# A change to a kernel

A Trainium2 kernel in raw Bass. Each change is traced through the code before it is run; then its result is given, and at the end why.

## The inputs

From the reference program:

~~~python
D_MODEL = 1024
BATCH = 1
SEQ = 256
DEPTH = 2
EPS = 1e-6
D_FF = 2816
CONV_WIDTH = 4
D_RG = D_MODEL // 2
RG_BLOCKS = 8
RG_C = 8.0
ML_HEADS = 4
D_ML = D_MODEL // 2
ML_HEAD_DIM = D_ML // ML_HEADS
ML_CHUNK = 128
D_AB_IN = 2 * D_RG + 4 * D_ML + 2 * ML_HEADS
NSA_HEADS = 16
NSA_GROUPS = 4
NSA_HEAD_DIM = 64
NSA_KV = NSA_GROUPS * NSA_HEAD_DIM
NSA_WIDTH = NSA_HEADS * NSA_HEAD_DIM
CMP_BLOCK = 32
CMP_STRIDE = 16
CMP_HIDDEN = 256
SEL_BLOCK = 64
SEL_TOPN = 8
WINDOW = 256
NSA_QBLOCK = 64
NSA_BRANCHES = 3
D_NSA_IN = NSA_WIDTH + 6 * NSA_KV + NSA_BRANCHES * NSA_HEADS
FORCED_SCORE = 1e6
N_EVEN = (DEPTH + 1) // 2
N_ODD = DEPTH // 2
DEPTH_2 = 1
CTX_LEN = 256
GRID_W = 64
POOL_WINDOWS = (2, 4, 8, 16)
POOL_WIDTH = D_MODEL // 2
POOL_GROUP = POOL_WIDTH // len(POOL_WINDOWS)
RET_HEADS = 4
RET_DK = 128
RET_DV = 256
RET_CHUNK = 128
ROPE_BASE = 10000.0
QK_WIDTH = RET_HEADS * RET_DK
V_WIDTH = RET_HEADS * RET_DV
OFF_POOL = 0
OFF_Q = OFF_POOL + POOL_WIDTH
def setup_inputs(seed=0):
    out = dict(first_inputs(seed))
    for name, value in second_inputs(seed + 1).items():
        if name != "x":
            out[name + "_2"] = value
    return out
def setup_inputs(seed=0):
    import zlib
    import numpy as np
    out = dict(_drawn_inputs(seed))
    spreads = {}
    factors = {'rg_b_r': 27.541,
     'rg_b_i': 8.0,
     'ml_conv_b': 5.144,
     'ml_b_i': 64.0,
     'nsa_pe_k': 8.0,
     'nsa_k_b1': 39.263,
     'nsa_v_b1': 7.943,
     'nsa_b_gate': 4.309,
     'norm_mix_g_2': 7.103,
     'norm_ffn_g_2': 36.376,
     'pool_scale_2': 3.134,
     'ret_norm_g_2': 24.036,
     'final_g_2': 7.757}
    for name, (base, spread) in spreads.items():
        noise = np.random.default_rng([zlib.crc32(name.encode()), seed]).standard_normal(out[name].shape)
        drawn = base * np.exp(spread * noise) if base else spread * noise
        out[name] = __import__('jax').numpy.asarray(drawn.astype(out[name].dtype))
    for name, factor in factors.items():
        out[name] = (out[name] * factor).astype(out[name].dtype)
    return out
~~~

## The kernel

This version passes the check below. Parts that the changes do not touch are left out, as marked.

~~~python
import concourse.bass as bass
from concourse import mybir
import numpy as np
from contextlib import ExitStack
F32 = mybir.dt.float32
F32R = mybir.dt.float32r
F16 = mybir.dt.float16
U32 = mybir.dt.uint32
ALU = mybir.AluOpType
ACT = mybir.ActivationFunctionType
AX = mybir.AxisListType
P = 128
T = 256
# ... lines 14 to 23 left out
CONV = 4
# ... lines 25 to 27 left out
N_CMP = (T - CMP_BLOCK) // CMP_STRIDE + 1
# ... lines 29 to 53 left out
        self.sem, self.base = sem, 0
    def at(self, n):
        return self.sem, n + self.base
class Chain:
    def __init__(self, eng, signal):
        self.eng, self.counter = eng, signal
    def __call__(self, ins):
        self.counter.base += 1
        ins.then_inc(self.counter.sem, 1)
# ... lines 63 to 65 left out
        self.nc, self.tag, self.at, self.end = nc, tag, start, end
# ... lines 67 to 78 left out
class Modulation:
    def __init__(self, kernel):
        self.k = kernel
        self.at = kernel.ring_end + 80384
# ... lines 83 to 88 left out
        self.rows, self.spill = work("rows", 2 * D), work("spill", D)
        self.late = [Arena(kernel.nc, f"modlate{kb}", kernel.ring_end + 1024 * kb, kernel.ring_end + 1024 * (kb + 4))("w", D)
                     for kb in (52, 65, 69, 73)]
        self.late_rows = Arena(kernel.nc, "modlaterows", kernel.ring_end + 48 * 1024, kernel.ring_end + 52 * 1024)("rows", D)
# ... lines 93 to 100 left out
    def cond_rows(self, part):
        return self.late_rows if part == "2B" else self.rows
    def load_rows(self, sp, part):
        rows = self.cond_rows(part)
        if COLUMNS[part][0]:
            sp.wait_ge(*self.summed.at(self.sums(COLUMNS[part][0])))
        sp.dma_start(rows, self.k.dram["cond_rows"][:, 0:rows.shape[1]].partition_broadcast(P).rearrange("p a d -> p (a d)")
                     ).then_inc(self.rows_here.sem, 16)
    def make_rows(self, act, part):
        at = list(COLUMNS).index(part) + 1
# ... lines 111 to 118 left out
    def column(self, dve, n, part):
        rows = self.cond_rows(part)
# ... lines 121 to 123 left out
        for s in range(2 if n < BOTH else 1):
            self.k.nc.vector.tensor_tensor_reduce(self.spill if n < BOTH and s == 0 else self.place(n), self.place(n),
                                                  rows[:, s * D:(s + 1) * D], 1.0, 0.0, ALU.mult, ALU.add,
# ... lines 127 to 152 left out
class Context:
    def __init__(self, kernel):
# ... lines 155 to 158 left out
        self.rows = work("in", TT * D).rearrange("p (t d) -> p t d", t=TT)
# ... lines 160 to 162 left out
        work.at = kernel.ring_end + 80 * 1024
# ... lines 164 to 173 left out
    def sync(self, sp):
        sp.wait_ge(*self.k.added.at(KD))
        sp.dma_start(self.rows, self.k.dram["ctx"].rearrange("(t p) d -> p t d", p=P)).then_inc(self.here.sem, 16)
# ... lines 177 to 181 left out
    def scalar_rows(self, act):
        s_ = self.k.nc.scalar
        act.wait_ge(*self.here.at(16 * 7))
        for t in range(TT):
            s_.activation(self.scaled_rows[:, t, :], self.rows[:, t, :], ACT.Square, accum_out=self.ss[:, t:t + 1]
# ... lines 187 to 190 left out
        s_.activation(self.scaled_rows[:, 1, :], self.rows[:, 1, :], ACT.Copy, scale=self.ss[:, 1:2]).then_inc(self.scaled.sem, 1)
    def vector_rows(self, dve):
# ... lines 193 to 206 left out
        v_.tensor_scalar(self.scaled_rows[:, 0, :], self.rows[:, 0, :], self.ss[:, 0:1], None, ALU.mult).then_inc(self.scaled.sem, 1)
# ... lines 208 to 239 left out
class Kernel:
# ... lines 241 to 267 left out
        self.first, self.tiles = 0, 0
# ... lines 269 to 308 left out
    def counters(self, *names):
        return [self.counter(n) for n in names]
# ... lines 311 to 313 left out
        at = (n - N_TILES + 4) % RAW * TILE
        return self.raw[:, at:at + TILE]
    def parts(self, n):
        at = (self.highs(n) - (N_TILES - len(WHOLE)) + 1) % SPLIT * TILE
# ... lines 318 to 345 left out
    def make_high(self, act, n, loop=0):
# ... lines 347 to 352 left out
        cut = slice(0, self.width(n))
        self.nc.scalar.activation(self.parts(n)[0][:, cut], self.raw_slot(n)[:, cut], ACT.Copy).then_inc(self.high_done.sem, 1)
    def make_lows(self, pool, used_end):
        end = min(used_end + SPLIT, self.first + self.tiles)
        def low(n, loop=0):
# ... lines 358 to 366 left out
            for at, done in ((0, self.low_begun), (middle, self.low_done)):
                cut = slice(at, at + middle)
# ... lines 369 to 464 left out
    def banked_squares_act(self, act, sq):
        act.wait_ge(*self.xlow.at(KD))
        for b in range(KD // 2):
            ins = self.nc.scalar.activation(sq[:, 2 * b:2 * b + 2, :], self.banked(b), ACT.Square)
        ins.then_inc(self.squared.sem, 1)
# ... lines 470 to 516 left out
    def cols_product(self, pe, g0, tile, actT, kn, b0, ready=None, done=None, banks=None):
        done = done or self.product_done
        for i in range(kn // 2):
# ... lines 520 to 522 left out
            for j in range(KD):
                if banks and i == j % 2 == 0:
                    pe.wait_ge(*banks(j // 2))
                for kk in range(2):
                    at = kk * D + j * P
                    last = self.mm(self.psum[b0 + j // 2][:, (j % 2) * T:(j % 2 + 1) * T],
                                   self.cut(w, slice(None), slice(at, at + P)), self.cut(actT, slice(None), 2 * i + kk),
# ... lines 530 to 535 left out
    def start(self):
        nc, ps = self.nc, self.psum
# ... lines 538 to 544 left out
        def _(sp):
# ... lines 546 to 550 left out
            for k in range(4):
                at = slice(k * 512, (k + 1) * 512)
# ... lines 553 to 580 left out
    def ffn(self, g0, gain, part, beside=None, skip=0, early=None):
        nc, ps = self.nc, self.psum
# ... lines 583 to 599 left out
        columns = lambda i: COLUMNS[part][each * (i - i0):each * (i - i0 + 1)] if i >= i0 else ()
# ... lines 601 to 604 left out
        bank = lambda i, up: ps[2 * (i % 2) + up]
# ... lines 606 to 631 left out
        def _(pe):
            def gate_up(i, second, loop):
# ... lines 634 to 638 left out
                for k in range(4):
# ... lines 640 to 651 left out
                    for c in range(4):
                        at = slice(k * 512 + c * P, k * 512 + (c + 1) * P)
# ... lines 654 to 656 left out
            def down(i, loop, start, stop):
# ... lines 658 to 661 left out
                for j in range(KD):
                    for f in range(2):
                        at = slice(f * D + j * P, f * D + (j + 1) * P)
# ... lines 665 to 694 left out
        def _(act):
            if first:
                for b in range(2):
                    self.spread_act(act, gain, (2 * b, 2 * b + 1))
                    for k in (2 * b, 2 * b + 1):
                        act.wait_ge(*(self.first_in[k] if k < 3 else self.loaded[0]).at(16))
                        at = slice(k * 512, (k + 1) * 512)
# ... lines 702 to 704 left out
                for i in (1, 2):
                    act.wait_ge(*self.loaded[i].at(16))
                    for k in range(4):
                        at = slice(k * 512, (k + 1) * 512)
# ... lines 709 to 746 left out
        def _(dve):
            if first:
                high, low = self.parts(g0)
                for b in range(2):
                    self.sum_dve(dve, b)
                    self.low_dve(dve, b, gain)
                    for k in (2 * b, 2 * b + 1):
                        at = slice(k * 512, (k + 1) * 512)
# ... lines 755 to 763 left out
                for i in (1, 2):
                    high, low = self.parts(g0 + i)
                    for k in range(4):
                        at = slice(k * 512, (k + 1) * 512)
# ... lines 768 to 820 left out
    def mm(self, out, lhsT, rhs, start, stop):
        if isinstance(lhsT, (tuple, list)):
            ins = self.product(out, lhsT, rhs, start, stop)
        else:
            ins = self.nc.tensor.matmul(out, lhsT, rhs, start=start, stop=stop)
        if self.owed:
            self.owed -= 1
            ins.then_inc(self.released.sem, 1)
        return ins
# ... lines 830 to 834 left out
    def settle(self, ins):
        if self.owed:
            self.owed -= 1
            ins.then_inc(self.released.sem, 1)
    def stationary_cols(self, out, w, c, actT, fresh=None, rest=None):
        for k in range(KD):
# ... lines 841 to 844 left out
            last = self.mm(out, self.cut(w, slice(None), slice(k * 256 + c * P, k * 256 + (c + 1) * P)),
                           self.cut(actT, slice(None), k), k == 0, k == KD - 1)
        return last
    def moving_cols(self, pe, outs, g0, tile, actT, done, last_use=True, fresh=None, between=None):
        for k in range(KD):
# ... lines 850 to 853 left out
            w = self.cut(self.ring_tile(pe, g0, tile + k // 4, k % 4 < 2), slice(None), slice((k % 4) * 512, (k % 4 + 1) * 512))
            for t in range(TT):
                last = self.mm(outs[t], self.cut(actT, slice(None), k, slice(t * P, (t + 1) * P)), w, k == 0, k == KD - 1)
# ... lines 857 to 860 left out
    def rows_product(self, pe, g0, tile, actT, kn, banks, done):
        for k in range(kn):
            w = self.ring_tile(pe, g0, tile + k // 2)
            for t in range(TT):
                for half in range(2):
                    at = (k % 2) * D + half * 512
                    last = self.mm(self.psum[banks[2 * t + half]][:, :],
                                   self.cut(actT, slice(None), k, slice(t * P, (t + 1) * P)),
                                   self.cut(w, slice(None), slice(at, at + 512)), k == 0, k == kn - 1)
# ... lines 870 to 922 left out
    def ab(self):
        nc, ps, G = self.nc, self.psum, G_AB
# ... lines 925 to 935 left out
        work.at = self.constants_end
# ... lines 937 to 952 left out
        def over(name, at, n, parts=P, dt=F32):
# ... lines 954 to 966 left out
        done, freed, tapped, conv, z, ifs, rows, silus, gelu = self.counters(
# ... lines 968 to 977 left out
        bank = lambda n: ps[BANK[n]]
# ... lines 979 to 1002 left out
        def _(pe):
# ... lines 1004 to 1011 left out
            def rows_half(n, half, between={}):
# ... lines 1013 to 1015 left out
                for k in range(4 * half, 4 * half + 4):
# ... lines 1017 to 1019 left out
                    for t in range(TT):
                        last = self.mm(bank(n + t)[:, :], self.cut(self.xT, slice(None), k, slice(t * P, (t + 1) * P)),
                                       self.cut(w, slice(None), slice((k % 4) * 512, (k % 4 + 1) * 512)), k == 0, k == KD - 1)
# ... lines 1023 to 1035 left out
            def out_tile(i):
                w = self.ring_tile(pe, G, AB_OUT[i])
                for j in range(KD):
                    for kk in range(2):
                        at = kk * D + j * P
                        k = 2 * i + kk
                        last = self.mm(ps[4 + j // 2][:, (j % 2) * T:(j % 2 + 1) * T], self.cut(w, slice(None), slice(at, at + P)),
# ... lines 1043 to 1052 left out
            for k in range(KD):
                last = self.mm(ps[5][0:36, 0:T], self.cut(wif_parts, slice(None), k), self.cut(self.xT, slice(None), k),
# ... lines 1055 to 1070 left out
            for p in range(4):
# ... lines 1072 to 1074 left out
                for i in range(2):
                    c = 2 * (p % 2) + i
                    last = self.mm(ps[GB[p]][:, i * T:(i + 1) * T], self.cut(w, slice(None), slice((4 * (p // 2) + c) * P,
                                   (4 * (p // 2) + c + 1) * P)), self.cut(xc_parts, slice(None), c), True, True)
# ... lines 1079 to 1132 left out
        def _(act):
# ... lines 1134 to 1148 left out
            for n, row in enumerate((ir, fr)):
                act.wait_ge(*rows.at(n + 1))
# ... lines 1151 to 1167 left out
            for p in range(4):
                act.wait_ge(*gates.at(p + 1))
                for i in range(2):
                    c = 2 * (p % 2) + i
                    ins = s_.activation((r, ig)[p // 2][:, c, :], pair(p)[:, i, :], ACT.Sigmoid, bias=cols[:, p // 2, c:c + 1])
                ins.then_inc(sig.sem, 1)
# ... lines 1174 to 1238 left out
        def _(dve):
# ... lines 1240 to 1250 left out
            def convolve(n):
# ... lines 1252 to 1254 left out
                for j in range(1, CONV):
                    ins = v_.scalar_tensor_tensor(acc if j < CONV - 1 else dst, src[:, j:j + T], taps[:, n, j:j + 1], acc,
                                                  ALU.mult, ALU.add)
                    if j < CONV - 1:
                        link(ins)
                ins.then_inc(conv.sem, 1)
# ... lines 1261 to 1269 left out
            for n, row in enumerate((ir, fr)):
                at = 32 * n
                v_.tensor_tensor(row, ps[5][at:at + 4, 0:T], self.R[at:at + 4, :], ALU.mult).then_inc(rows.sem, 1)
# ... lines 1273 to 1304 left out
            for b in range(2):
                ins = v_.scalar_tensor_tensor(u[:, 2 * b:2 * b + 2, :], u[:, 2 * b:2 * b + 2, :], 1.0, tanh[b],
                                              ALU.add, ALU.mult)
            ins.then_inc(u2.sem, 1)
# ... lines 1309 to 1330 left out
            link(v_.reciprocal(rcP, dnP))
            dve.wait_ge(*hsq.at(8))
            link(v_.tensor_tensor(ssP, rcP, ss, ALU.mult))
            link(v_.tensor_copy(rc, rcP))
            v_.tensor_tensor(ssP, ssP, rc, ALU.mult).then_inc(n1.sem, 1)
            dve.wait_ge(*ydone.at(2))
            v_.tensor_tensor(yA[1], r, yA[0].bitcast(F32), ALU.subtract).then_inc(ydone.sem, 1)
            dve.wait_ge(*n2.at(1))
            link(v_.reciprocal(rt, rt))
            v_.tensor_tensor(rt, rcP, rt, ALU.mult).then_inc(comb.sem, 1)
            dve.wait_ge(*comb.at(1))
            dve.wait_ge(*omade.at(2))
            for t in (1, 0):
                for h in range(4):
                    ins = v_.scalar_tensor_tensor(xs[:, t, h * P:(h + 1) * P], bank(18 + t)[:, h * P:(h + 1) * P],
                                                  rt[:, 4 * t + h:4 * t + h + 1], Hn[:, t, h, 0:128], ALU.mult, ALU.mult)
                ins.then_inc(n3.sem, 1)
            for c in range(4):
                dve.wait_ge(*yhigh.at(2 * (c // 2) + 2))
                v_.scalar_tensor_tensor(yB[1][:, 4 + c, :], ps[c // 2][:, (c % 2) * T:(c % 2 + 1) * T],
                                        cols[:, 3, c:c + 1], yB[0][:, 4 + c, :].bitcast(F32), ALU.mult, ALU.subtract
                                        ).then_inc(ylow.sem, 1)
        self.end_update()
        self.end_sums()
        self.update, self.closing = ("one", 4, None), G + AB_OUT[3]
    def nsa_constants(self):
        work = Arena(self.nc, "nsac", self.ring_end + 20 * 1024, self.keep)
        w2, pe_, b1, gw, gb, causal, cm, blocks = (
            work(name, n) for name, n in (("w2", 384), ("pe", 32), ("b1", 4), ("gw", 384), ("gb", 48), ("causal", 384),
                                          ("cm", 32), ("blocks", 8)))
        self.nsa_small = (w2.rearrange("p (k n) -> p k n", k=2), pe_, b1, gw.rearrange("p (k n) -> p k n", k=KD), gb, causal,
                          cm.rearrange("p (t n) -> p t n", t=TT), blocks, self.counter("nsa_small"))
        self.nsa_small_end = work.at
    def load_nsa_constants(self, sp):
        w2, pe_, b1, gw, gb, causal, cm, blocks, small = self.nsa_small
        for dst, name in ((pe_, "nsa_pe"), (gw.rearrange("p k n -> p (k n)"), "nsa_gw"),
                          (w2.rearrange("p k n -> p (k n)"), "nsa_w2"), (b1, "nsa_b1"), (causal[:, 0:P], "nsa_causal"),
                          (causal[:, T:], "nsa_causal"), (cm.rearrange("p t n -> p (t n)"), "nsa_cmp"),
                          (blocks, "nsa_blocks")):
            sp.dma_start(dst, self.dram[name]).then_inc(small.sem, 16)
        sp.dma_start(gb, self.dram["nsa_gb"].partition_broadcast(P).rearrange("p a d -> p (a d)")).then_inc(small.sem, 16)
    def nsa(self):
        nc, ps, G = self.nc, self.psum, G_NSA
        v_, s_ = nc.vector, nc.scalar
        self.begin_stage()
        SC = NSA_DH ** -0.5
        w2, pe_, b1, gw, gb, causal, cm, blocks, small = self.nsa_small
        work = self.arena("nsa")
        sq = work("sq", KD * T).rearrange("p (k t) -> p k t", k=KD)
        qT = work("qT", 8 * T).rearrange("p (c t) -> p c t", c=8)
        kT = [work(f"kT{i}", 2 * T).rearrange("p (c t) -> p c t", c=2) for i in range(2)]
        work.at = self.nsa_small_end
        cneg = work("cneg", 32).rearrange("p (t n) -> p t n", t=TT)
        grow = work("grow", T, parts=48)
        X = [work(f"cmpX{i}", 2 * T).rearrange("p (g u) -> p g u", g=4) for i in range(2)]
        XP = [[work(f"cmpX{i}{n}", (64 + m) * 8).rearrange("p (w j) -> p w j", j=8) for m, n in enumerate(("first", "second"))]
              for i in range(2)]
        vv = work("vv", TT * 512).rearrange("p (t n) -> p t n", t=TT)
        gates = work("gates", TT * 48).rearrange("p (t h b) -> p t h b", t=TT, b=3)
        hrow = work("hrow", 256)
        hid = [work(f"hid{i}", 2 * 64).rearrange("p (c g n) -> p c g n", c=2, g=4) for i in range(2)]
        hidR = work("hidR", 4 * P).rearrange("p (a c r n) -> p a c r n", a=2, c=2, r=4)
        kbd = work("kbd", 64).rearrange("p (a b n) -> p a b n", a=2, b=2)
        Vbd = work("Vbd", 2 * 512).rearrange("p (a h d) -> p a h d", a=2, h=8)
        Sc = work("Sc", TT * 256).rearrange("p (t h n) -> p t h n", t=TT, h=16)
        cs = work("cs", 96)
        cPT = work("cPT", 512).rearrange("p (a t) -> p a t", a=2)
        SB = [work(f"SB{i}", 768).rearrange("p (b n) -> p b n", b=2) for i in range(4)]
        PT = [work(f"PT{i}", 768).rearrange("p (b n) -> p b n", b=2) for i in range(2)]
        nm = [work(f"nm{i}", 4) for i in range(4)]
        sums = [work(f"sums{i}", 4) for i in range(4)]
        coef = [work(f"coef{i}", 4) for i in range(4)]
        gw_parts = tuple(work(f"gw{n}", 384, dt=F32R).rearrange("p (k n) -> p k n", k=KD) for n in ("high", "low"))
        grows, gturn, done, fd, z, gsplit, gsum, gated, turned_r, made_r, vdone, vready = self.counters(
            "nsa_gate_rows", "nsa_gates_turned", "nsa_done", "nsa_freed", "nsa_zero", "nsa_gw", "nsa_gates", "nsa_gates_ready",
            "nsa_root_turned", "nsa_root_column", "nsa_v", "nsa_v_ready")
        hdone, hrows, hturn, hready, c2, kready, c4, vbd, cscore, cexp, cpt, cpte, mxs, csum, repl = self.counters(
            "cm_hidden", "cm_rows", "cm_rows_turned", "cm_gelu", "cm_k2", "cm_k", "cm_R", "cm_vbd",
            "cm_scores", "cm_exp", "cm_turned", "cm_PT", "cm_max", "cm_scaled", "cm_repl")
        (sscaled,) = self.counters("at_scaled_dve")
        sco, masked, sexp, scoef, sscale, stn, spa, spd, spv, ohigh, olow = self.counters(
            "at_scores", "at_masked", "at_exp", "at_coef", "at_scaled", "at_turned", "at_PT_act", "at_PT_dve", "at_values",
            "at_o_high", "at_o_low")
        positions, = self.counters("nsa_positions")
        gain = self.gains[:, 4, :]
        TILE_OF = [0, 1, 2, 3, 4, 9, 10, 11]
        BANK = [0, 1, 2, 3, 5, 6, 7] + [n % 4 for n in range(11)]
        bank = lambda n: ps[BANK[n]]
        before = lambda n: max([m for m in range(n) if BANK[m] == BANK[n]], default=-1)
        steps = [(c, br) for c in range(8) for br in range(2)]
        NS = len(steps)
        @self.block.sync
        def _(sp):
            self.loads(sp, G + 18)
        @self.block.gpsimd
        def _(pool):
            g_ = nc.gpsimd
            pool.wait_ge(*self.added.at(KD))
            self.clear_retired()
            g_.memset(causal[:, P:T], 0.0).then_inc(z.sem, 1)
            for i in range(2):
                g_.memset(XP[i][1][:, 64, :], 0.0).then_inc(z.sem, 1)
                g_.memset(hid[i].rearrange("p c g n -> p (c g n)"), 0.0).then_inc(z.sem, 1)
            g_.memset(kbd.rearrange("p a b n -> p (a b n)"), 0.0).then_inc(z.sem, 1)
            self.make_lows(pool, G + 2)
            pool.wait_ge(*small.at(16 * 9))
            for i in range(2):
                pool.wait_ge(*fd.at(2 * i + 2))
                for m in range(2):
                    at = pe_[:, 16 * i + 8 * m:16 * i + 8 * m + 8].unsqueeze(1).to_broadcast([P, 64, 8])
                    g_.tensor_tensor(XP[i][m][:, 0:64, :], X[i].rearrange("p g (n j) -> p (g n) j", j=8), at, ALU.add
                                     ).then_inc(positions.sem, 1)
            self.make_lows(pool, G + 12)
            for n in range(NS):
                pool.wait_ge(*scoef.at(n + 1))
                for b, t, cut in ((0, 0, slice(0, P)), (0, 1, slice(P, 384)), (1, 0, slice(0, P))):
                    w = SB[n % 4][:, b, cut]
                    last = g_.tensor_scalar(w, w, coef[n % 4][:, 2 * t + b:2 * t + b + 1], 1.0, ALU.mult, ALU.mult)
                last.then_inc(sscale.sem, 1)
            self.make_lows(pool, G + 18)
        @self.block.tensor
        def _(pe):
            def project(n):
                if before(n) >= 0:
                    pe.wait_ge(*fd.at(before(n) + 1))
                w = self.ring_tile(pe, G, TILE_OF[n // 2], n % 2 == 0)
                self.stationary_cols(bank(n)[:, 0:T], w, n % 2, self.xT, pe if n == 0 else None,
                                     lambda: self.ring_tile(pe, G, TILE_OF[n // 2])).then_inc(done.sem, 1)
                if n % 2:
                    self.give_back(TILE_OF[n // 2])
            def hidden():
                for jj in range(16):
                    for i in range(2):
                        w = self.ring_tile(pe, G, 5 + i + 2 * (jj // 8))
                        at = (jj % 8) * 256
                        blk = XP[i][jj // 8][:, jj // 8:jj // 8 + 64, jj % 8]
                        last = self.mm(ps[5][64 * i:64 * i + 64, 0:256], blk, w[:, at:at + 256], jj == 0, jj == 15)
                    if jj % 8 == 7:
                        for i in range(2):
                            self.give_back(5 + i + 2 * (jj // 8))
                last.then_inc(hdone.sem, 1)
            for n in range(8):
                project(n)
                if n == 3:
                    pe.wait_ge(*self.kept.at(1))
                    self.sums_pe(pe, 4)
                if 3 <= n < 6:
                    pe.wait_ge(*self.kept.at(n - 1))
            self.columns_pe(pe, 4, turned_r)
            project(8)
            project(9)
            pe.wait_ge(*made_r.at(1))
            pe.wait_ge(*gsplit.at(2))
            for k in range(KD):
                last = self.mm(ps[4][0:48, 0:T], self.cut(gw_parts, slice(None), k), self.cut(self.xT, slice(None), k),
                               k == 0, k == KD - 1)
            last.then_inc(gsum.sem, 1)
            pe.wait_ge(*fd.at(5))
            pe.wait_ge(*z.at(6))
            pe.wait_ge(*positions.at(4))
            hidden()
            project(10)
            pe.wait_ge(*grows.at(1))
            for t in range(TT):
                last = nc.tensor.transpose(ps[4][:, T + t * 48:T + (t + 1) * 48], grow[:, t * P:(t + 1) * P], self.ident[0:48, 0:48])
            last.then_inc(gturn.sem, 1)
            pe.wait_ge(*fd.at(7))
            pe.wait_ge(*hrows.at(1))
            for hc in range(2):
                last = nc.tensor.transpose(ps[7][:, hc * P:(hc + 1) * P], hrow[:, hc * P:(hc + 1) * P], self.ident)
            last.then_inc(hturn.sem, 1)
            project(11)
            pe.wait_ge(*hready.at(1))
            pe.wait_ge(*fd.at(6))
            for hc in range(2):
                last = self.mm(ps[6][:, 256:320], w2[:, hc, 0:128], hid[0][:, hc, :, :].rearrange("p g n -> p (g n)"),
                               hc == 0, hc == 1)
            last.then_inc(c2.sem, 1)
            project(12)
            pe.wait_ge(*kready.at(2))
            pe.wait_ge(*fd.at(12))
            for t in range(TT):
                for c in range(8):
                    at = t * 256 + c * 32
                    last = self.mm(ps[5][:, at:at + 32], qT[:, c, t * P:(t + 1) * P],
                                   kbd[:, c // 4, :, :].rearrange("p b n -> p (b n)"), True, True)
            last.then_inc(cscore.sem, 1)
            project(13)
            project(14)
            pe.wait_ge(*repl.at(2))
            for a in range(2):
                for hc in range(2):
                    rep = hidR[:, a, hc, :, :].rearrange("p r n -> p (r n)")
                    last = self.mm(ps[6][:, a * 64:(a + 1) * 64], rep, w2[:, hc, 128:192], hc == 0, hc == 1)
            last.then_inc(c4.sem, 1)
            project(15)
            def scores(n):
                c, br = steps[n]
                if n:
                    pe.wait_ge(*masked.at(n))
                else:
                    pe.wait_ge(*fd.at(16))
                    pe.wait_ge(*csum.at(1))
                for t in range(TT):
                    for b in range(2):
                        rows = slice(64 * b, 64 * b + 64)
                        last = nc.tensor.matmul(ps[4 + b][:, 0:P] if t == 0 else ps[4 + b][:, P:384],
                                                qT[rows, c, t * P:(t + 1) * P], kT[br][rows, c // 4, 0:(t + 1) * P],
                                                start=True, stop=True)
                last.then_inc(sco.sem, 1)
            def compressed_turn():
                pe.wait_ge(*csum.at(1))
                pe.wait_ge(*hready.at(2))
                for a in range(2):
                    for t in range(TT):
                        last = nc.tensor.transpose(ps[7][:, (2 * a + t) * P:(2 * a + t + 1) * P],
                                                   Sc[:, t, 8 * a:8 * a + 8, :].rearrange("p h n -> p (h n)"), self.ident)
                last.then_inc(cpt.sem, 1)
            pe.wait_ge(*fd.at(14))
            self.moving_cols(pe, [ps[1 + t][:, :] for t in range(TT)], G, 12, self.xT, vdone,
                             between={2: lambda: scores(0), 4: lambda: scores(1), 5: compressed_turn, 6: lambda: scores(2)})
            def turn(n):
                pe.wait_ge(*sscale.at(n + 1))
                pe.wait_ge(*sscaled.at(n + 1))
                if n:
                    pe.wait_ge(*spa.at(n))
                    pe.wait_ge(*spd.at(n))
                else:
                    pe.wait_ge(*cpte.at(1))
                    pe.wait_ge(*vbd.at(2))
                for b in range(2):
                    for j in range(3):
# ... lines 1563 to 1577 stand in the diff
                    for b in range(2):
                        col = br * 256 + (2 * (c // 4) + b) * 64
                        last = nc.tensor.matmul(o[64 * b:64 * b + 64, t * P:T], vv[:, t, col:col + 64],
                                                PT[n % 2][:, b, 0:T] if t == 0 else PT[n % 2][:, b, T:384],
                                                start=False, stop=True, skip_group_check=True)
                last.then_inc(spv.sem, 1)
            for n in range(3, NS + 4):
                if n < NS:
# ... lines 1586 to 1591 stand in the diff
        @self.block.scalar
        def _(act):
            self.spread_act(act, gain)
            act.wait_ge(*small.at(16 * 9))
            s_.activation(gw_parts[0], gw, ACT.Copy).then_inc(gsplit.sem, 1)
            self.make_high(act, G + 2)
            self.banked_squares_act(act, sq)
            self.make_high(act, G + 3)
            self.root_act(act, 4)
            for n in (4, 9, 10):
                self.make_high(act, G + n)
            g2 = gates.rearrange("p t h b -> p (t h b)")
            act.wait_ge(*gsum.at(1))
            s_.activation(grow, ps[4][0:48, 0:T], ACT.Copy).then_inc(grows.sem, 1)
            act.wait_ge(*hdone.at(1))
            s_.activation(hrow, ps[5][:, 0:256], ACT.Copy).then_inc(hrows.sem, 1)
            act.wait_ge(*hturn.at(1))
            act.wait_ge(*z.at(6))
            for i in range(2):
                for hc in range(2):
                    at = P * hc + 64 * i
                    ins = s_.activation(hid[i][:, hc, :, 0:N_CMP],
                                        ps[7][:, at:at + 64].rearrange("p (g n) -> p g n", g=4)[:, :, 0:N_CMP],
                                        ACT.Gelu_apprx_tanh, bias=b1[:, 2 * i + hc:2 * i + hc + 1])
                ins.then_inc(hready.sem, 1)
            self.make_high(act, G + 11)
            act.wait_ge(*c2.at(1))
            for b in range(2):
                half = slice(64 * b, 64 * b + 64)
                s_.activation(kbd[half, :, b, :], ps[6][half, 256:320].rearrange("p (a b n) -> p a b n", a=2, b=2)[:, :, b, :],
                              ACT.Copy).then_inc(kready.sem, 1)
            act.wait_ge(*hready.at(2))
            for a in range(2):
                both = hid[1][:, :, 2 * a:2 * a + 2, :].rearrange("p c b n -> p c (b n)")
                s_.activation(hidR[:, a], both.unsqueeze(2).to_broadcast([P, 2, 4, 32]), ACT.Copy).then_inc(repl.sem, 1)
            act.wait_ge(*gated.at(1))
            s_.activation(g2, g2, ACT.Sigmoid).then_inc(gated.sem, 1)
            self.make_high(act, G + 12)
            act.wait_ge(*mxs.at(1))
            s_.activation(ps[5][:, :], ps[5][:, :], ACT.Exp, scale=SC).then_inc(cexp.sem, 1)
            self.make_high(act, G + 13)
            self.make_high(act, G + 14)
            def exps(n):
                act.wait_ge(*masked.at(n + 1))
                if n >= 4:
                    act.wait_ge(*scoef.at(n - 3))
                for b in range(2):
                    for t, cut in enumerate((slice(0, P), slice(P, 384))):
                        w = SB[n % 4][:, b, cut]
                        last = s_.activation(w, w, ACT.Exp, scale=-1.0, bias=nm[n % 4][:, 2 * t + b:2 * t + b + 1],
                                             accum_out=sums[n % 4][:, 2 * t + b:2 * t + b + 1])
                last.then_inc(sexp.sem, 1)
            exps(0)
            exps(1)
            act.wait_ge(*cpt.at(1))
            s_.activation(cPT.rearrange("p a t -> p (a t)"), ps[7][:, :], ACT.Copy).then_inc(cpte.sem, 1)
            exps(2)
            act.wait_ge(*made_r.at(1))
            for t in range(TT):
                act.wait_ge(*vdone.at(t + 1))
                s_.activation(vv[:, t, :], ps[1 + t][:, :], ACT.Copy, scale=self.rcol[:, t:t + 1]).then_inc(vready.sem, 1)
            def o_high(j):
                act.wait_ge(*spv.at(4 * j + 4))
                for k in (2 * j, 2 * j + 1):
                    s_.activation(self.xT[0][:, k, :], ps[j][:, (k % 2) * T:(k % 2 + 1) * T], ACT.Copy).then_inc(ohigh.sem, 1)
            for n in range(NS + 3):
                if n >= 3:
                    act.wait_ge(*stn.at(n - 2))
                    if n >= 5:
                        act.wait_ge(*spv.at(n - 4))
                    s_.activation(PT[(n - 3) % 2][:, 0, :], ps[6][:, 0:384], ACT.Copy).then_inc(spa.sem, 1)
                if 3 <= n < NS:
                    exps(n)
                if n in (3, 8):
                    self.make_high(act, G + 14 + (n + 2) // 5)
                if n >= 8 and n % 4 == 0:
                    o_high(n // 4 - 2)
            o_high(3)
            for n in (1, 2, 3):
                self.make_high(act, self.ahead(G + 16, n))
        @self.block.vector
        def _(dve):
# ... lines 1674 to 1681 left out
            def unit(n):
                dve.wait_ge(*done.at(n + 1))
                b = bank(n)
                if n < 4:
                    for h in range(2):
                        rows = slice(64 * h, 64 * h + 64)
                        for odd in range(2):
                            ins = v_.tensor_tensor(X[n // 2][64 * odd:64 * odd + 64, 2 * (n % 2) + h, :], b[rows, odd:T:2],
                                                   self.R[rows, odd:T:2], ALU.mult)
                else:
                    o = qT[:, n - 4, :] if n < 12 else kT[(n - 12) // 2][:, n % 2, :]
                    ins = v_.tensor_tensor(o, b[:, 0:T], self.R, ALU.mult)
                ins.then_inc(fd.sem, 1)
# ... lines 1695 to 1703 left out
            for t in range(TT):
                ins = v_.scalar_tensor_tensor(gates[:, t, :, :].rearrange("p h b -> p (h b)"), ps[4][:, T + t * 48:T + (t + 1) * 48],
                                              self.rcol[:, t:t + 1], gb, ALU.mult, ALU.add)
            ins.then_inc(gated.sem, 1)
# ... lines 1708 to 1739 left out
            for a in range(2):
                v_.tensor_tensor(Vbd[:, a, :, :], ps[6][:, a * 64:(a + 1) * 64].unsqueeze(1).to_broadcast([P, 8, 64]),
                                 blocks.unsqueeze(2).to_broadcast([P, 8, 64]), ALU.mult).then_inc(vbd.sem, 1)
            def coefs(n):
                c, br = steps[n]
# ... lines 1745 to 1749 left out
                v_.tensor_tensor(o, o, gates[:, :, 2 * c:2 * c + 2, 1 + br], ALU.mult).then_inc(scoef.sem, 1)
# ... lines 1751 to 1758 left out
            for n in range(NS + 3):
                if n < NS:
# ... lines 1761 to 1764 left out
                    for b in range(2):
                        for t, cut in enumerate((slice(0, P), slice(P, 384))):
# ... lines 1767 to 1810 left out
    def second(self):
        nc, ps, G = self.nc, self.psum, G_SECOND
        v_, s_ = nc.vector, nc.scalar
        self.begin_stage()
        KS = RET_DK ** -0.5
        c = self.context
        def at(name, kb, cols, dt=F32):
            return Arena(nc, f"mix2_{name}", self.ring_end + 1024 * kb - 64 * (kb >= 16), self.keep)(name, cols, dt=dt)
# ... lines 1819 to 1822 left out
        rows_ = at("rows", 12, 512).rearrange("p (s t) -> p s t", s=2)
# ... lines 1824 to 1842 left out
        S = at("S", 72, 2048).rearrange("p (s h e) -> p s h e", s=2, h=4)
# ... lines 1844 to 1852 left out
        both, shaped, lgy, lge, lgr = self.counters("s2_root_both", "s2_shaped", "s2_lgy", "s2_lge", "s2_lg")
# ... lines 1854 to 1996 left out
        def _(act):
# ... lines 1998 to 2000 left out
            def evict(n):
                v, b, who = units[n]
                for t in range(TT):
                    act.wait_ge(*done.at(2 * n + t + 1))
                    src, half = ps[(2 * n + t) % 4][:, :], slice(((b + 1) % 2) * 512, ((b + 1) % 2) * 512 + 512)
                    if b == 0:
                        ins = s_.activation(pn[:, t, :], src, ACT.Copy)
                    elif b == 1:
                        ins = s_.activation(qkn[:, t, 0:512], src, ACT.Copy)
                    elif b == 2:
                        ins = s_.activation(kc[:, t, :] if who == "c" else qkn[:, t, 512:], src, ACT.Copy, scale=KS)
                    else:
                        ins = s_.activation((vc if who == "c" else vn)[:, t, half], src, ACT.Copy)
                    ins.then_inc(freed.sem, 1)
# ... lines 2015 to 2023 left out
            for k in range(KD):
                ins = s_.activation(sq2[:, k, :], self.x[:, k, :], ACT.Square, scale=self.gains[:, 8, k:k + 1])
            ins.then_inc(self.squared.sem, 1)
# ... lines 2027 to 2133 left out
        def _(dve):
# ... lines 2135 to 2173 left out
            for t in range(TT):
# ... lines 2175 to 2181 left out
                ins = v_.tensor_tensor(hi, rc_, rd_, ALU.add)
                if t == 0:
                    link(ins)
            ins.then_inc(roped.sem, 2)
# ... lines 2186 to 2268 left out
    def peer(self):
        nc, ps, G, mod = self.nc, self.psum, G_PEER, self.modulation
# ... lines 2271 to 2291 left out
        A = Arena(nc, "peerA", a_at, self.keep)("A", N * T).rearrange("p (n t) -> p n t", t=T)
        last_tile = Arena(nc, "peerL", a_at, self.keep)("last", 2 * D, dt=F32R).rearrange("p (s n) -> p s n", s=2)
        halves_of = lambda m, part: last_tile[:, part, :] if m == 2 * N - 1 else (high, low)[part][:, m % 2, :]
        at = lambda name, kb, cols: Arena(nc, f"peerT_{name}", self.ring_end + 1024 * kb - 64 * (kb >= 16), self.keep)(name, cols)
        keys = at("keys", 0, TILE)
        mod.rows = [at(f"row{i}", 8 + 2 * i, 512) for i in range(2)]
# ... lines 2298 to 2333 left out
        PIECES = [(0, slice(0, 512)), (0, slice(512, 1024)), (1, slice(0, 512)), (1, slice(512, 768)), (1, slice(768, 1024))]
# ... lines 2335 to 2345 left out
        def _(sp):
# ... lines 2347 to 2352 left out
            for m in range(2 * N):
                if m >= 3:
                    sp.wait_ge(*made_low.at(2 * (m - 3) + 2))
                half = slice(0, D) if m < N else slice(D, 2 * D)
# ... lines 2357 to 2370 left out
        def _(pool):
            self.make_lows(pool, N_TILES)
            for m, h in ((m, h) for m in range(2 * N) for h in range(2)):
                if m < 2 * N - 1:
                    cut = slice(h * 512, (h + 1) * 512)
# ... lines 2376 to 2383 left out
        def _(pe):
# ... lines 2385 to 2434 left out
            for k in range(KD):
                pe.wait_ge(*xlow.at(k + 1))
                for n in range(2):
                    last = self.mm(ps[n][:, 0:T], self.cut(w, slice(None), slice(k * 256 + n * P, k * 256 + (n + 1) * P)),
                                   self.cut(self.xT, slice(None), k), k == 0, k == KD - 1)
# ... lines 2440 to 2442 left out
            for i in range(2):
                mod.turn(pe, i, ps[6 + i], mod.rows[i])
# ... lines 2445 to 2457 left out
            for n in range(N):
# ... lines 2459 to 2461 left out
                if n == TURN_AT:
                    pe.wait_ge(*tk3.at(1))
                    for t in range(TT):
                        for b, src in enumerate((weight, i1, i2)):
                            rows = src.rearrange("p (t r) k -> p t (r k)", t=TT)[:, t]
                            last = nc.tensor.transpose(ps[2 + b // 2][:, (b % 2) * T + t * P:(b % 2) * T + (t + 1) * P],
                                                       rows, self.ident)
# ... lines 2469 to 2504 left out
        def _(act):
# ... lines 2506 to 2511 left out
            def split(m, h):
# ... lines 2513 to 2519 left out
                cut = slice(h * 512, (h + 1) * 512)
                s_.activation(halves_of(m, 0)[:, cut], xraw[:, m % 3, cut], ACT.Copy).then_inc(made_high.sem, 1)
            def gelu(n):
                act.wait_ge(*used.at(2 * n + 2))
                w = weighted(n)
                if w:
                    ins = s_.activation(ps[n % 2][:, 0:w], ps[n % 2][:, 0:w], ACT.Gelu)
                if w < T:
                    ins = s_.activation(A[:, n, w:], ps[n % 2][:, w:T], ACT.Gelu)
                ins.then_inc(gelued.sem, 1)
# ... lines 2530 to 2554 left out
            mod.row(act, ps[6], mod.rows[0])
# ... lines 2556 to 2559 left out
            mod.row(act, ps[7], mod.rows[1])
# ... lines 2561 to 2637 left out
        def _(dve):
            link = Chain(dve, self.dve_chain)
            def top16(rows, src, spare, values, index):
                n0 = rows[0]
                for r in rows:
                    last = v_.max(values[:, r, 0:8], src[:, r - n0, :])
                link(last)
                for r in rows:
                    last = v_.max_index(index[:, r, 0:8], values[:, r, 0:8], src[:, r - n0, :])
                for r in rows:
                    last = v_.match_replace(spare[:, r - n0, :], values[:, r, 0:8], src[:, r - n0, :], -3.0e38)
                link(last)
                for r in rows:
                    last = v_.max(values[:, r, 8:16], spare[:, r - n0, :])
                link(last)
                for r in rows:
                    last = v_.max_index(index[:, r, 8:16], values[:, r, 8:16], spare[:, r - n0, :])
                link(last)
            def unit_rows(q):
                o = slice(4 * (q % 4), 4 * (q % 4) + 4)
# ... lines 2658 to 2699 left out
            for b in range(4):
                r = slice(4 * b, 4 * b + 4)
# ... lines 2702 to 2770 left out
            for h in range(2):
                m, cut = 2 * N - 1, slice(h * 512, (h + 1) * 512)
# ... lines 2773 to 2783 left out
            def mean(t):
                i = 2 * t
                dve.wait_ge(*tailed.at(i + 2))
                add = v_.scalar_tensor_tensor(squares[:, i:i + 1], squares[:, i:i + 1], EPS, squares[:, i + 1:i + 2], ALU.add, ALU.add)
                if t:
                    link(add)
                    dve.wait_ge(*tailed.at(5))
                    add = v_.tensor_tensor(squares[:, i:i + 1], squares[:, i:i + 1], squares[:, 4:5], ALU.add)
# ... lines 2792 to 2809 left out
    k.tiles = tiles
# ... lines 2811 to 2837 left out
    tiles = []
    downs = rows_tiles(w_down)
    for i in range(FFN_GROUPS):
        both = np.concatenate([w_gu[:, 256 * i:256 * (i + 1)], w_gu[:, D_FF + 256 * i:D_FF + 256 * (i + 1)]], 1)
# ... lines 2842 to 2852 left out
def nsa_q_order():
    order = []
    for c in range(8):
        for g in (2 * (c // 4), 2 * (c // 4) + 1):
            head = 4 * g + c % 4
            order += list(range(head * NSA_DH, (head + 1) * NSA_DH))
    return order
def layout(x, ffn1_norm, ffn1_w_gu, ffn1_w_down, mix_norm, ffn2_norm, ffn2_w_gu, ffn2_w_down, ab_w_in,
# ... lines 2861 to 2866 left out
    tiles = ffn_tiles(ffn1_w_gu[0], ffn1_w_down[0])
# ... lines 2868 to 2939 left out
    rows = T // 64
    row, col = np.repeat(np.arange(rows, dtype=np.float32), 64), np.tile(np.arange(64, dtype=np.float32), rows)
# ... lines 2942 to 2983 left out
~~~

## The check

Each version is built for the chip and then run in the instruction-level simulator with its race detector on. The run must end, and the outputs must be finite and agree with the reference within bounds. A version can fail by a data race, a semaphore race, a deadlock, NaN or inf, wrong values, a read of memory that it has not written, or a refusal by the build. The simulator fills memory that was never written with NaN and refuses most reads of bytes that still belong to an earlier tile.

## Change 1, to the kernel above

~~~diff
--- before.py
+++ after.py
@@ -1563,15 +1563,18 @@
                         last = nc.tensor.transpose(ps[6 + b][:, j * P:(j + 1) * P], SB[n % 4][:, b, j * P:(j + 1) * P], self.ident)
                         self.settle(last)
                 last.then_inc(stn.sem, 1)
+            def compressed_values():
+                pe.wait_ge(*vbd.at(2))
+                pe.wait_ge(*vready.at(2))
+                for a in range(2):
+                    for j in range(4):
+                        c, rows = 4 * a + j, slice(32 * j, 32 * j + 32)
+                        last = nc.tensor.matmul(ps[c // 2][:, (c % 2) * T:(c % 2 + 1) * T],
+                                                Vbd[rows, a, 2 * j:2 * j + 2, :].rearrange("p h d -> p (h d)"),
+                                                cPT[rows, a, :], start=c % 2 == 0, stop=True, skip_group_check=True)
             def values(n):
                 c, br = steps[n]
                 o = ps[c // 2][:, (c % 2) * T:(c % 2 + 1) * T]
-                if n == 0:
-                    pe.wait_ge(*vbd.at(2))
-                    pe.wait_ge(*vready.at(2))
-                if br == 0:
-                    nc.tensor.matmul(o, Vbd[:, c // 4, 2 * (c % 4):2 * (c % 4) + 2, :].rearrange("p h d -> p (h d)"),
-                                     cPT[:, c // 4, :], start=c % 2 == 0, stop=True, skip_group_check=True)
                 pe.wait_ge(*spa.at(n + 1))
                 pe.wait_ge(*spd.at(n + 1))
                 for t in range(TT):
@@ -1586,6 +1589,8 @@
                     scores(n)
                 if n < NS + 3:
                     turn(n - 3)
+                if n == 4:
+                    compressed_values()
                 if n >= 4:
                     values(n - 4)
             self.cols_product(pe, G, 14, self.xT, KD, 4, olow)
~~~

### Trace

1. The diff, hunk by hunk.
- Hunk 1a adds `compressed_values()` on TensorE: waits on `vbd` and `vready`, then eight matmuls into `ps[0..3]` with `lhsT = Vbd[rows, a, 2j:2j+2, :]` and `rhs = cPT[rows, a, :]`, `rows = 32j:32j+32`, `start = c % 2 == 0`.
- Hunk 1b removes from `values(n)` the `n == 0` waits on `vbd` and `vready`, and the 128-row matmul issued when `br == 0`.
- Hunk 2 calls `compressed_values()` at `n == 4`, after `turn(1)` and before `values(0)`.

2. The waits that moved. Before, `pe.wait_ge(*vbd.at(2))` and `pe.wait_ge(*vready.at(2))` stood at the head of `values(0)`, reached at `n == 4`. Now they stand at the head of `compressed_values()`, at the same trip, just ahead of `values(0)`. `values` reads `vv`, written by `s_.activation(vv[:, t, :], ps[1 + t][:, :], ...)` with `vready` raised once per `t`; the wait for 2 still precedes it on the TensorE stream. No increment was added or removed, so no count moves.

3. Is `cPT` written before the new reads? `s_.activation(cPT..., ps[7][:, :], ACT.Copy).then_inc(cpte.sem, 1)` writes all 512 columns on 128 partitions. `turn(0)`, at `n == 3`, holds `pe.wait_ge(*cpte.at(1))`, one trip earlier. `Vbd[:, a, :, :]` is written whole for `a = 0, 1` by VectorE, with `vbd` reaching 2. Both operands are written and ordered.

4. Are banks 0 to 3 free at `n == 4`? The old code first wrote `ps[0]` at `n = 4`, `ps[1]` at `n = 8`, `ps[2]` at `n = 12`, `ps[3]` at `n = 16`. All four are now written at `n = 4`. `BANK[n]` for `n >= 7` is `(n - 7) % 4`: projections 12, 13, 14, 15 use banks 1, 2, 3, 0, and 11 uses bank 0. `scores(0)` waits `fd.at(16)`, so `unit(15)` and every earlier unit have finished reading. `moving_cols` writes `ps[1]`, `ps[2]`; ScalarE reads them into `vv`, and `vready.at(2)` covers both reads. `o_high(j)` reads `ps[j]` only after `spv.at(4j + 4)`. No cross-engine access to these banks is left open.

5. Is the product the same with 32 rows? `cPT[:, a, :]` is the transpose of `Sc[:, t, 8a:8a+8, :]` flattened `(h n)` with `n = 16`, so partition `p` is head `p // 16` of eight. Column block `c % 4 = j` of `Vbd` holds heads `2j`, `2j+1`, which belong to partitions `32j` to `32j+31`. `Vbd` is `ps[6]` times `blocks`, broadcast over `d`; if `blocks` is the head mask that the name `Vbd` suggests, the other 96 rows contributed zeros. The contents of `nsa_blocks` are in left-out lines, so this rests on the layout alone. The indices agree: `c // 4 = a`, `c % 4 = j`.

6. The written-bits, bank by bank. For bank 0: `c = 0` has `start=True`, output on 128 partitions (`lhsT` is 32 by 128), columns 0:256; it clears the bits of the whole bank and writes its half. `c = 1` has `start=False`, columns 256:512, bits clear, so it overwrites. `values(0..3)` then add with `start=False` onto set bits. Banks 1 to 3 go the same way, and `scores`, `turn` use banks 4 to 7 only. In program order the sums come out right.

7. Are the new operands legal? `lhsT` is `[32, 128]` and `rhs` is `[32, 256]`, both starting at partition `32j`, that is 0, 32, 64, 96; the output starts at partition 0 and spans 256 fp32 columns, inside one bank. The Trainium skill, "TensorE: Matmul & The Clock Gate", says the tile position follows the operands' start partitions at 0/32/64/96, the row from `lhsT`/`rhs`, and lists four K=32 row tiles at (0,0) to (96,0) as a measured packing. So each `j` is a distinct row tile, and the four positions are allowed there. Whether the builder adds a limit of its own is not in the printed lines.

8. The neighbours on TensorE, run by hand.
- `a=0, j=0`: `c=0`, rows 0:32, `ps[0]` columns 0:256.
- `a=0, j=1`: `c=1`, rows 32:64, `ps[0]` columns 256:512.
- `a=0, j=2`: `c=2`, rows 64:96, `ps[1]` columns 0:256.
- `a=0, j=3`: `c=3`, rows 96:128, `ps[1]` columns 256:512.
- `a=1`: `c=4..7`, the same row ranges, banks 2, 2, 3, 3.

Each pair (0,1), (2,3), (4,5), (6,7) is two consecutive matmuls from different row tiles into one bank, each on all four quadrants. Does anything order them beyond the queue? The loop has no `wait_ge` between matmuls, no `then_inc`, and `last` is never used; the only waits are the two above the loop.

9. Is queue order enough for such a pair? The TensorE page says matmuls in different row groups run concurrently, starting about 4 ns apart; they start and end in program order but overlap. The Trainium skill, "PSUM — Partial Sum Buffer", states that different row tiles cannot access one PSUM bank at the same time, that software has to synchronise them, and that two TensorE writes from different row tiles of one tiling mode into one bank and quadrant raise the collision error at four or more fp32 columns per matmul. Here each writes 256 columns, and disjoint columns of a bank still count as the same bank. `skip_group_check=True` is named for the accumulation group and places no wait. The pair `c=0`, `c=1` is a bank conflict with nothing between them.

10. Does the existing row-tiled code contradict this? `scores(n)` uses rows `64b:64b+64` and writes `ps[4 + b]`: each row tile has its own bank, and the two writes to one bank (`t = 0, 1`) come from the same row tile. The removed matmul used all 128 rows, as do those in `values`, whose `o[64*b:64*b+64]` slices are column tiles on disjoint partitions. The old code kept the rule; the new loop is the first printed place to break it.

11. The remaining places. `values(0)` follows with full-row matmuls into `ps[0]`, behind waits on `spa` and `spd`; those do not name the new matmuls, a lesser concern than step 9. No new wait can close a cycle: `vbd`, `vready` were awaited at this same point before. No space is added.

12. Weighing. Waits, written operands, bank hand-over and written-bits all close. The one fault that holds on every schedule is the unsynchronised pair of row tiles 0:32 and 32:64 writing `ps[0]`, repeated in banks 1 to 3. A builder refusal of the operand at partition 96 would come earlier, but no printed line supports it. The forecast is a PSUM bank conflict reported as a data race at `c = 1`.

Verdict before the run: it fails with a data race (chance of passing: 22 in 100).

### Result

The version failed with a data race.

~~~text
PsumBankConflict: PSUM bank conflict (core 0): PE WRITE(bank0) and the earlier PE WRITE(bank0) both use PSUM bank 0, partitions 0-31, and nothing orders them: the earlier instruction is PE instruction #6108 and engine PE is only synchronized with PE instructions through #6097. PSUM collision: two Tensor Engine matmuls from different row tiles (stationary operands at SBUF partitions 0 and 32, tiling mode 32x128) write the same PSUM bank quadrant (partitions 0-127 and 0-127) without ordering. The PE array runs different row tiles of one tiling mode concurrently; on trn2 this is NRT error 1004 (PSUM_COLLISION) at 4 or more fp32 columns per matmul and silently wrong sums at 1-2 columns.
Prior Instruction I-6281 :  PE Matmult wait:S[nsa_v_ready]>=2 out=[dt.float32@bank0_set:[[512, 128], [1, 256]]] in=[dt.float32@nsa_cPT_5404_set:[[512, 32], [1, 256]], dt.float32@nsa_Vbd_5401_set:[[1024, 32], [1, 128]]] start_tensor_calc=True stop_tensor_calc=True tile_size=(32, 128) tile_position=(0, 0) 
Current Instruction I-6282 :  PE Matmult out=[dt.float32@bank0_set+256:[[512, 128], [1, 256]]] in=[dt.float32@nsa_cPT_5404_set+16384:[[512, 32], [1, 256]], dt.float32@nsa_Vbd_5401_set+32896:[[1024, 32], [1, 128]]] start_tensor_calc=False stop_tensor_calc=True tile_size=(32, 128) tile_position=(32, 0) 
~~~

## Trying a fix

Steps 8 and 9 found it: I-6281 and I-6282 are `c = 0` and `c = 1`, row tiles 0 and 32, both on bank0. The repair tried here puts a completion wait between the two products of every bank; even `c` first, then odd, needs one for all four.

~~~diff
--- before.py
+++ after.py
@@ -1567,10 +1567,13 @@
                 pe.wait_ge(*vbd.at(2))
                 pe.wait_ge(*vready.at(2))
-                for a in range(2):
-                    for j in range(4):
-                        c, rows = 4 * a + j, slice(32 * j, 32 * j + 32)
+                for odd in range(2):
+                    for c in range(odd, 8, 2):
+                        a, j = c // 4, c % 4
+                        rows = slice(32 * j, 32 * j + 32)
                         last = nc.tensor.matmul(ps[c // 2][:, (c % 2) * T:(c % 2 + 1) * T],
                                                 Vbd[rows, a, 2 * j:2 * j + 2, :].rearrange("p h d -> p (h d)"),
                                                 cPT[rows, a, :], start=c % 2 == 0, stop=True, skip_group_check=True)
+                    last.then_inc(vbd.sem, 1)
+                    pe.wait_ge(*vbd.at(3 + odd))
             def values(n):
                 c, br = steps[n]
~~~

Each pass writes four different banks, and its last matmul completes before the next pass, or `values(0)`, starts. `vbd` stands at 2 when TensorE adds to it, since TensorE has waited for 2, so 3 and 4 are unambiguous and no semaphore is added. The even pass still clears each bank before the odd one writes. The remaining risks are a use of `vbd` in left-out lines and the contents of `nsa_blocks`; both look small. Chance of passing: 88 in 100.

The patched version passed the check.

The run confirms that the build takes the patched loop and that the added increments on `vbd` agree with its other uses, the left-out lines included. It was not run on a chip. The patch cures the fault, and its wait for `vbd.at(4)` adds more order than the message calls for. Row tiles of the even pass and of the odd pass no longer run concurrently; within a pass nothing was added between them.

## Why change 1 failed

The rule stands in the message and in the Trainium skill, "PSUM — Partial Sum Buffer": different row tiles of one tiling mode run concurrently, and software must order their writes to one bank and quadrant. The removed matmul used all 128 rows, a single row tile, so queue order was enough for these banks. A chip would be harmed too: at 256 fp32 columns per matmul, both sources give error 1004.

The trace in hindsight. Steps 8 and 9 decided it: they listed the two row tiles writing `ps[0]` with no wait between them.

The result settles step 7's doubt: the build accepts the 32-row operands, and the patched version uses partition 96 too. Step 5 rested on the left-out `nsa_blocks`; the patched version keeps those slices and agrees with the reference in the simulator. Step 11's lesser concern, `values(0)` writing `ps[0]` with no wait naming the new matmuls, is closed in the patched version by the wait for `vbd.at(4)`, so its run does not show whether that place needed a wait.

To carry over. When a change narrows matmul operands to slices of 32 or 64 partitions, list row tile and PSUM bank for each matmul in issue order. Two different row tiles of one tiling mode that write the same bank and quadrant, even at disjoint columns, need a wait that implies the earlier matmul's completion, as in the patch, or an explicit drain between them.
